# Transformer block: feed-forwards, gated dual self-attention, cross-attention, layer norms

A Trainium2 kernel in Tile, and a series of changes to it. Each change is traced through the code, then its result is given.

The kernel queues work items with `self.add` and streams the weights named by those items. Activations, and the forms that `split` prepares, are held as a high and a low float32r part, and the matmuls of `mm_tok`, `mm_pair` and `mm_sums` sum three of the four part products into PSUM. `pair_group` walks the contraction two 128-row blocks at a time: a plain step goes to `mm_pair`, and a step listed in `at` goes to `mm_sums`, which uses seven block products, four of them from precomputed forms of the activations, and collects four shared ones in `qs`. `_pairs` exchanges the two column halves of every step named in its `turned` list. Blocks with one slot per tag are reused across phases, and Tile orders every write and read by the tiles they touch.

## The inputs

The reference program's inputs, by name, type and shape:

~~~text
x: float32 [1, 256, 2048]
mem: float32 [1, 256, 2048]
ffn1_w_in: float32 [1, 2048, 11008]
ffn1_w_out: float32 [1, 5504, 2048]
ln_ffn1_g: float32 [1, 2048]
ln_ffn1_b: float32 [1, 2048]
w_in: float32 [1, 2048, 8256]
gate_bias: float32 [1, 4096]
rel_bias: float32 [1, 16, 257]
q_a_norm: float32 [1, 512]
w_q_b: float32 [1, 512, 3072]
kv_a_norm: float32 [1, 512]
w_kv_b: float32 [1, 512, 4096]
w_o_a: float32 [1, 1024, 2048]
w_o_b: float32 [1, 2048, 2048]
w_out: float32 [1, 2048, 2048]
ln_mix_g: float32 [1, 2048]
ln_mix_b: float32 [1, 2048]
mem_ln_g: float32 [1, 2048]
mem_ln_b: float32 [1, 2048]
w_xq: float32 [1, 2048, 2048]
w_xkv: float32 [1, 2048, 4096]
w_xo: float32 [1, 2048, 2048]
ln_x_g: float32 [1, 2048]
ln_x_b: float32 [1, 2048]
ffn2_w_in: float32 [1, 2048, 11008]
ffn2_w_out: float32 [1, 5504, 2048]
ln_ffn2_g: float32 [1, 2048]
ln_ffn2_b: float32 [1, 2048]
~~~

## The kernel

This version passes the check below. Parts that the changes do not touch are left out, as marked.

~~~python
import math
from contextlib import ExitStack, nullcontext
import concourse.bass as bass
import concourse.tile as tile
from concourse import mybir
from concourse.masks import make_identity
from concourse._compat import with_exitstack
F32 = mybir.dt.float32
F32R = mybir.dt.float32r
I32 = mybir.dt.int32
U16 = mybir.dt.uint16
AF = mybir.ActivationFunctionType
ALU = mybir.AluOpType
AX = mybir.AxisListType
PSUM = bass.MemoryType.PSUM
P = 128
S = 256
D = 2048
KT = D // P
D_FF = 5504
NF = D_FF // P
NG = D_FF // 512
F_SPLIT = (24, 19)
SUMS_IN = {2: ("X0", 0), 4: ("X0", 1), 6: None}
AT_FIRST = 4, 6
SUMS_OUT = ({3: ("X1", 0), 5: ("X1", 1), 7: ("X0", 0), 9: ("X0", 1)},
            {3: ("X1", 0), 5: ("X1", 1), 7: ("X0", 0)})
SUMS_YB = {4: ("T0", 0), 6: ("T0", 1), 2: None}
AT_YB = (2, 4, 6), (4, 6)
SUMS_XQ = {4: ("H5", 0), 6: ("H5", 1), 2: None}
SUMS_XV = {4: ("T3", 0), 6: ("T3", 1), 2: None}
SUMS_XO = {2: None, 4: ("H2", 0), 6: ("H2", 1)}
AT_XQ = (4, 6), (2, 4, 6)
AT_XV = (2, 4, 6), (4, 6)
SUM_HOME = ("X2", "X3"),
A_HEADS, A_DIM = 16, 64
B_HEADS, NOPE, ROPE, V_DIM = 16, 128, 64, 128
X_HEADS, X_DIM = 4, 512
LORA = 512
MAX_REL = 128
ALPHA = 2.0 ** 0.25
LN_EPS = 1e-5
RMS_EPS = 1e-6
NEG = -1e30
MAGIC = 0x5F3759DF
UNITS = 2
SOON, NEAR, LATE = 400, 100, -400
WARM = 9
HEADS = ("H4", "H5", "X2", "X3")
KEYS = ("X0", "X1", "X2", "X3")
VALUES = ("T0", "T1", "T2", "X0")
QUERIES = ("T2", "T2", "X0", "X1")
PASSES = ((0, 0), (0, 1), (1, 0))
VEC = {}
_n = 0
for _name, _w in (
    ("ln_ffn1_g", KT), ("ln_ffn1_b", KT), ("ln_mix_g", KT), ("ln_mix_b", KT),
    ("mem_ln_g", KT), ("mem_ln_b", KT), ("ln_x_g", KT), ("ln_x_b", KT),
    ("q_a_norm", 4), ("kv_a_norm", 4),
):
    VEC[_name] = (_n, _w)
    _n += _w
N_VEC = _n
GB = ["ln_ffn1", "ln_mix", "ln_x", "ln_ffn2"]
class Act:
    def __init__(self, blocks):
        self.blocks = blocks
    def both(self, kt):
        return self.blocks[kt // 4][:, kt % 4, :, :].rearrange("p a s -> p (a s)")
    def at(self, half, kt):
        return self.blocks[kt // 4][:, kt % 4, half, :]
    def blk(self, half, kt0, n):
        assert kt0 // 4 == (kt0 + n - 1) // 4
        return self.blocks[kt0 // 4][:, kt0 % 4:kt0 % 4 + n, half, :]
class Sums:
    def __init__(self, ap, tags, stage=None):
        self.ap, self.m, self.tags, self.stage = ap, ap.shape[1] // 4, tags, stage
class Kernel:
    def __init__(self, ctx, tc, t, out):
        self.tc, self.nc, self.t, self.out = tc, tc.nc, t, out
        def pool(name, bufs=1, **kw):
            return ctx.enter_context(tc.tile_pool(name=name, bufs=bufs, **kw))
# ... lines 83 to 99 left out
    def block(self, tag, shape=(P, 8, S), dt=F32):
        return self.blocks.tile(list(shape), dt, tag=tag, name=self.name(tag))
    def act(self, tags):
        return Act([self.block(g, (P, 4, 2, S), F32R) for g in tags])
    def w2(self, shape=(P, 512), dt=F32):
        return self.work.tile(list(shape), dt, tag="w2", bufs=6, name=self.name("w2"))
    def w1(self, shape=(P, S), dt=F32):
        return self.work.tile(list(shape), dt, tag="w1", bufs=6, name=self.name("w1"))
    def sm(self, tag, n, dt=F32, bufs=None):
        return self.small.tile([P, n], dt, tag=tag, name=self.name(tag), **({"bufs": bufs} if bufs else {}))
    def mm_tile(self):
        return self.ps_mm.tile([P, 512], F32, tag="mm", name=self.name("mm"))
    def at_tile(self):
        return self.ps_at.tile([P, 512], F32, tag="at", name=self.name("at"))
    def vec(self, name, j):
        return self.vecs[:, VEC[name][0] + j:VEC[name][0] + j + 1]
    def add(self, fn, *weights, held=0, prio=0):
        self.items.append((fn, weights, held, prio))
    def prio(self, offset):
        return self.tc.high_priority(offset=offset) if offset else nullcontext()
    def collect(self, build, *args):
        kept, self.items = self.items, []
        build(*args)
        got, self.items = self.items, kept
        return got
    def weave(self, main, side, prio=SOON):
        for i in range(len(main) + 1):
            for f in side.get(i, ()):
                self.add(f, prio=prio, held=main[i][2] if i < len(main) else 0)
            if i < len(main):
                self.items.append(main[i])
# ... lines 131 to 188 left out
    def weight_sums(self, raw, m, t):
# ... lines 190 to 194 left out
        return t
    def split(self, src, hi, lo):
        copied = self.nc.scalar.copy(hi, src)
        self.nc.vector.tensor_tensor(lo, src, hi.bitcast(F32), ALU.subtract)
        return copied
    def halves(self, src, hi, lo):
        n = src.shape[1]
        for c in range(0, n, 1024):
# ... lines 203 to 206 left out
        return hi, lo
    def mm_wide(self, ps, w, x, kts=range(KT), c=0):
        n = len(kts)
        hi, lo = ([v[:, c + j * P:c + (j + 1) * P] for j in range(n)] for v in w)
        for j, kt in enumerate(kts):
            self.nc.tensor.matmul(ps, hi[j], x.both(kt), start=(j == 0), stop=False)
        for j, kt in enumerate(kts):
            self.last_mm = self.nc.tensor.matmul(ps[:, :S], lo[j], x.at(0, kt), start=False, stop=(j == n - 1))
    def total(self, ps, out=None, scale=1.0):
        t = self.w1()
        if scale == 1.0:
            self.nc.scalar.copy(t, ps[:, S:])
            self.nc.vector.tensor_tensor(t if out is None else out, t, ps[:, :S], ALU.add)
        else:
            self.nc.scalar.mul(t, ps[:, S:], scale)
            self.nc.vector.scalar_tensor_tensor(t if out is None else out, ps[:, :S], scale, t, ALU.mult, ALU.add)
        return t
    def mm_tok(self, ps, tt, w, x, kts, start, stop, c=0, m=512):
        n = len(kts)
        for wi in range(2):
            for j, kt in enumerate(kts):
                for xi in range(2 - wi):
                    self.last_mm = self.nc.tensor.matmul(
                        ps, x.at(xi, kt)[:, tt * P:(tt + 1) * P], w[wi][:, j * 512 + c:j * 512 + c + m],
                        start=(start and j + wi + xi == 0), stop=(stop and j == n - 1 and wi == 1),
                    )
    def mm_pair(self, ps, w, n, x, kts, first, last):
        for wi in range(2):
            for j, kt in enumerate(kts):
                for tt in range(2):
                    for g in range(2):
                        c = (2 * j + g) * n
                        for xi in range(2 - wi):
                            self.last_mm = self.nc.tensor.matmul(
                                ps[tt, g][:, :n], x.at(xi, kt)[:, tt * P:(tt + 1) * P], w[wi][:, c:c + n],
                                start=first and j + wi + xi == 0, stop=last and j == len(kts) - 1 and wi == 1,
                            )
    def sum_forms(self, x, k, out):
# ... lines 245 to 247 left out
        (a11, a21), (a12, a22) = ((v[:, i, :P], v[:, i, P:]) for i in range(2))
        for j, (a, b, op) in enumerate(((a21, a22, ALU.subtract), (f[:, 0], a11, ALU.subtract),
                                        (a12, f[:, 1], ALU.add), (a11, a21, ALU.subtract))):
            nc.vector.tensor_tensor(f[:, j], a, b, op)
# ... lines 252 to 254 left out
        else:
            self.split(f, out[:, 0], out[:, 1])
    def forms_step(self, e, homes, c, x, fresh=True):
        def fn():
            if homes[c] is None:
                out = [self.w1((P, 2, P), F32R) for _ in range(4)]
                e[c] = [[out[j][:, a] for a in (0, 1)] for j in range(4)]
            else:
                tag, k = homes[c]
                if k == 0 and fresh or tag not in e:
                    e[tag] = self.block(tag, (P, 2, 2, 4, P), F32R)
                out = e[tag][:, k]
                e[c] = [[out[:, a, j, :] for a in (0, 1)] for j in range(4)]
            self.sum_forms(x(), 2 * c, out)
        return fn
    def mm_sums(self, ps, qs, w, m, x, forms, k, first, last):
        def plain(kt, tt):
            return [x.at(a, kt)[:, tt * P:(tt + 1) * P] for a in (0, 1)]
        n5, s2, n3, s3 = forms
        for v, parts in (
                (w[0], ((ps[0, 0], plain(k + 1, 0), 2, False),
                        (ps[0, 1], n3, 1, False),
                        (qs[0], plain(k, 0), 0, True))),
                (w[1], ((qs[1], n5, 0, True),
                        (qs[3], s3, 1, True),
                        (qs[2], s2, 2, True),
                        (ps[1, 0], plain(k + 1, 1), 3, False)))):
            for wi in range(2):
                for bank, a, c, own in parts:
                    for xi in range(2 - wi):
                        self.last_mm = self.nc.tensor.matmul(
                            bank[:, :m], a[xi], v[wi][:, c * m:(c + 1) * m],
                            start=own and first and wi + xi == 0, stop=own and last and wi == 1)
    def rsqrt(self, v, y, a):
        nc = self.nc
        nc.vector.tensor_scalar(y.bitcast(I32), v.bitcast(I32), -0.5, float(MAGIC - 2 ** 22 - 2 ** 30), ALU.mult, ALU.add)
        for _ in range(3):
            if v.shape[1] == 1:
                nc.vector.tensor_scalar(a, y, y, v, ALU.mult, ALU.mult)
# ... lines 294 to 298 left out
    def ln_begin(self, n=4):
        return self.small.tile([P, 5, 6], F32, tag="bn", name=self.name("bn"))[:, :n, :]
    def ln_piece(self, st, h, n):
        self.nc.vector.bn_stats(st[:, n, :], h[:, n * 512:(n + 1) * 512])
    def ln_scale(self, st, plain=None):
        nc = self.nc
        mv, v, y, a = (self.sm(k, n, bufs=2) for k, n in (("mv", 2), ("v", 1), ("y", 1), ("a", 1)))
        nc.vector.bn_aggr(mv, st)
        nb = self.sm("nb", 1, bufs=2)
        if plain:
            nc.vector.tensor_scalar(nb, mv[:, 0:1], -1.0, None, ALU.mult)
            plain(nb)
        nc.vector.tensor_scalar(v, mv[:, 1:2], LN_EPS, -0.5, ALU.add, ALU.mult)
        self.rsqrt(v, y, a)
        if not plain:
            self.chain = nc.vector.scalar_tensor_tensor(nb, mv[:, 0:1], -1.0, y, ALU.mult, ALU.mult)
        return mv[:, 0:1], y, nb
    def ln_T(self, h, mr, tt, ln, xT, qs=range(4)):
        nc = self.nc
        mean, r, nb = mr
        for q in qs:
# ... lines 320 to 322 left out
            else:
                nc.scalar.activation(hs, hs, AF.Identity, bias=nb, scale=r)
            ps = self.at_tile()
            with self.tc.issue_after(self.last_mm.ins):
# ... lines 327 to 342 left out
    def ln_steps(self, ln, st, x):
        def steps(tt):
            e = {}
            def scale():
                e["mr"] = self.ln_scale(st[tt])
            def quarters(qs):
                def fn():
                    if tt == 0 and qs[0] == 0:
                        x["T"] = self.act(["T0", "T1", "T2", "T3"])
                    self.ln_T(self.h[tt], e["mr"], tt, ln, x["T"], qs)
# ... lines 353 to 366 left out
    def setup(self):
# ... lines 368 to 371 left out
        self.vecs = self.const.tile([P, N_VEC], F32, name="vecs")
        self.ident = self.const.tile([P, P], F32, name="ident")
        make_identity(nc, self.ident)
        self.mask = self.const.tile([P, 3 * P], F32, name="mask")
        nc.gpsimd.memset(self.mask, 0.0)
        self.mask_out(self.mask)
        self.krope = self.const.tile([P, 2, S], F32, name="krope")
        nc.gpsimd.memset(self.krope, 0.0)
        self.h = [self.res.tile([P, D], F32, tag=f"h{i}", name=f"h{i}") for i in range(2)]
# ... lines 381 to 437 left out
    def raw_tile(self):
        return self.wraw.tile([P, 2048], F32, tag="raw", name=self.name("raw"))
    def unit(self):
        return (self.whi.tile([P, 2048], F32R, tag="hi", name=self.name("hi")),
                self.wlo.tile([P, 2048], F32R, tag="lo", name=self.name("lo")))
    def ffn(self, tag, xT, st, first=None, steps=None, late=None, before=None, tags=None):
        t = self.t
        f0 = bank = 0
        turn = None
        fx = {}
        for half, nf in enumerate(F_SPLIT):
            hid, fh, homes = Act([]), {}, SUMS_OUT[half]
            end = half == len(F_SPLIT) - 1
            form = lambda c, fh=fh, homes=homes, hid=hid: self.forms_step(fh, homes, c, lambda: hid)
            for g in range(-(-nf // 4)):
                j, n = f0 // 4 + g, min(4, nf - 4 * g)
                qs, ps = {}, {}
                if j == 2 and first is not None:
                    self.add(self.load_rest)
                if j == 0 and first is not None:
                    main, (ps, qs, fx) = [], first
                    self.add(lambda qs=qs: self.shared(qs, 512), prio=SOON)
                elif j == 0 and before:
                    main = self.collect(self.first_group, tag, xT, before, ps, fx)
                else:
                    src = t[tag + "_w_in"][j] if n == 4 else t[tag + "_w_in_r"][0]
                    main = self.collect(self.pair_group, bank, src, n * P, KT, xT, SUMS_IN, fx, ps, qs, None, SUM_HOME + ("H5",))
                if turn and n < 4:
                    turn[5] = turn.pop(6)
                self.weave(main, turn or {}, prio=0)
                for c, (home, _) in homes.items():
                    if home == "X1" and c // 2 == g - 1:
                        self.add(form(c))
                hidden, turn = self.hidden(ps, bank, g, n, hid, qs)
                self.add(hidden, prio=SOON)
                if before and 2 <= j < 6:
                    self.add(lambda q=j - 2: self.gb_apply(2, self.h, (q,)), prio=LATE)
                if j == 0 and first is not None:
                    for c in set(SUMS_IN) - set(AT_FIRST):
                        self.add(self.forms_step(fx, SUMS_IN, c, xT, False))
                bank ^= 1
            if end and late:
                self.add(lambda: setattr(self, "cut", True))
            def out(hid=hid):
                x = lambda: hid
                src = [t[tag + "_w_out"][g, :, f0 * 1024:(f0 + nf) * 1024] for g in range(2)]
                self.out_pair(bank, src[0], 0, nf, x, homes, fh, half == 0, st if end else None,
                              SUM_HOME + ("H5",) if end else SUM_HOME)
                if end:
                    self.out_proj(tag + "_w_out_r", nf, x, False, st, steps, tags, 2, cut=tags is None)
                else:
                    self.out_pair(bank ^ 1, src[1], 1, nf, x, homes, fh, half == 0, None)
            main = self.collect(out)
            side = dict(turn)
            if end and late:
                side[len(main) - 6] = [late]
            for c, (home, k) in homes.items():
                if home == "X0":
                    side[4 + 2 * k] = side.get(4 + 2 * k, []) + [form(c)]
            if not end:
                for i in range(2):
                    side[len(main) - 3 + i] = [self.forms_step(fx, SUMS_IN, tuple(SUMS_IN)[i], xT)]
            self.weave(main, side, prio=0)
            turn = None
            f0 += nf
    def out_pair(self, bank, src, g, nk, x, at, fx, scale, st, sums_in=SUM_HOME):
        nc, h = self.nc, self.h
        ps, qs = {}, {}
        def shared():
            for (tt, a), s in qs["add"].items():
                c = (2 * g + a) * 512
                hs = h[tt][:, c:c + 512]
                if scale:
                    nc.vector.scalar_tensor_tensor(hs, hs, ALPHA, s, ALU.mult, ALU.add)
                else:
                    nc.vector.tensor_tensor(hs, hs, s, ALU.add)
        def finish():
            for tt in range(2):
                for a in range(2):
                    self.finish(tt, 2 * g + a, ps[tt, a], scale and not at, st)
        self.pair_group(bank, src, 512, nk, x, at, fx, ps, qs, shared, sums_in)
        self.add(finish)
    def group_tile(self, j):
        return self.at_tile() if j % 2 else self.mm_tile()
    def group_tiles(self, j):
        return {(tt, g): self.group_tile(j) for tt in range(2) for g in range(2)}
    def pair_group(self, bank, src, n, nk, x, at, fx, ps, qs, then=None, sums_in=SUM_HOME):
        steps = -(-nk // 2)
        sums = [c for c in range(steps) if c in at]
        for c in range(steps):
            kts = range(2 * c, min(2 * c + 2, nk))
            ap = src[:, kts[0] * 2 * n:(kts[-1] + 1) * 2 * n]
            if c in at:
                def fn(w, c=c):
                    if c == sums[0]:
                        qs.update((a, self.group_tile(bank + 1)) for a in range(4))
                    self.mm_sums(ps, qs, w, n, x(), fx[c], 2 * c, c == sums[0], c == sums[-1])
                self.add(fn, Sums(ap, *sums_in))
                if c == sums[-1]:
                    self.add(lambda: self.shared(qs, n), prio=SOON)
                    if then:
                        self.add(then)
                continue
            def fn(w, c=c, kts=kts):
                if c == 0:
                    ps.update(self.group_tiles(bank))
                self.mm_pair(ps, w, n, x(), kts, c == 0, c == steps - 1)
            self.add(fn, ap)
    def shared(self, qs, n):
        nc = self.nc
        a, b, u, c = (self.w2()[:, :n] for _ in range(4))
        q = [qs[i][:, :n] for i in range(4)]
        nc.scalar.copy(a, q[0])
        nc.scalar.copy(b, q[1])
        nc.vector.tensor_tensor(u, a, q[2], ALU.add)
        nc.vector.tensor_tensor(b, b, u, ALU.subtract)
        nc.vector.tensor_tensor(u, u, q[3], ALU.add)
        nc.vector.tensor_tensor(c, b, q[3], ALU.subtract)
        qs["add"] = {(0, 0): a, (0, 1): b, (1, 0): u, (1, 1): c}
    def first_group(self, tag, xT, before, ps, fx):
        t = self.t
        kept = {}
        def part(tt, g, tags=None, held=0, keep=False, again=False):
            def fn(w=None):
                if keep:
                    kept[g] = w
                w = kept.pop(g) if again else w
                if g == 0:
                    ps[tt, 1] = self.group_tile(0)
                self.mm_tok(ps[tt, 1], tt, w, xT(), range(4 * g, 4 * g + 4), g == 0, g == 3)
            ap = t[tag + "_gate"][0, :, g * 2048:(g + 1) * 2048]
            self.add(fn, *(() if again else ((ap, tags),)), held=held)
        first = self.collect(lambda: self.skewed(
            part, (), (None, None, ("X0", "X1", "early"), ("H4", "H5"))))
        self.weave(first, dict(zip((0, 3, 4), before)))
        for g in range(4):
            def fn(w, g=g):
                for tt in range(2):
                    if g == 0:
                        ps[tt, 0] = self.group_tile(0)
                    self.mm_tok(ps[tt, 0], tt, w, xT(), range(4 * g, 4 * g + 4), g == 0, g == 3)
            self.add(fn, t[tag + "_up"][0, :, g * 2048:(g + 1) * 2048])
            if g:
                self.add(self.forms_step(fx, SUMS_IN, tuple(SUMS_IN)[g - 1], xT))
    def hidden(self, ps, j, g, n, hid, qs):
        nc = self.nc
        s, u = {}, {}
# ... lines 585 to 607 left out
        return product, {2: [send], 6: [turn]}
    def finish(self, tt, n, ps, scale, st):
        nc, h = self.nc, self.h
        hs = h[tt][:, n * 512:(n + 1) * 512]
# ... lines 612 to 615 left out
        if st is not None:
            if n == 0:
                st[tt] = self.ln_begin(5 if self.cut and tt else 4)
            self.ln_piece(st[tt], h[tt], n)
    def out_proj(self, wname, nk, x, scale, st, steps=None, tags=None, n0=0, other=False, cut=False):
        nc, t, h = self.nc, self.t, self.h
        groups = [list(range(i, min(i + 4, nk))) for i in range(0, nk, 4)]
# ... lines 623 to 625 left out
        kept = {}
        def part(n, tts, i, ps, tags=None, held=0, keep=False, again=False):
            grp = groups[i]
            def fn(w=None):
# ... lines 630 to 660 left out
        if steps is not None:
            self.skewed(lambda tt, j, **kw: part(3, (tt,), last + j, ps, **kw), steps(0), tags)
    def skewed(self, part, steps, tags=None):
        tags = tags or (None, None, ("X0", "X1", "next"), ("X2", "X3", "next"))
        held = [sum(g is None for g in tags[:j]) for j in range(5)]
# ... lines 666 to 668 left out
        self.weave(main, dict(zip((0, 3, 4), steps)))
    def softmax(self, s, spans, src=None, scale=1.0):
        nc = self.nc
        src = s if src is None else src
# ... lines 673 to 693 left out
    def join(self, s, u, n, behind=None):
        with self.tc.issue_after((behind or self.next_hi).ins):
            self.nc.scalar.copy(self.words(u, n).rearrange("p (c k) -> p k c", k=2),
                                self.words(s, n).rearrange("p (k c) -> p k c", k=2))
    def transpose_p(self, s, cols, halves=False):
        ps = self.at_tile()
        for i, c in enumerate(cols):
            self.nc.tensor.transpose(ps[:, i * P:(i + 1) * P], s[:, c:c + P], self.ident)
        if halves:
            pT = [self.w2(dt=F32R) for _ in range(2)]
            self.split(ps, *pT)
            return pT
        pT = self.w2()
        self.nc.scalar.copy(pT[:, :len(cols) * P], ps[:, :len(cols) * P])
        return pT
    def mixer(self, xT, st, steps):
        nc, t = self.nc, self.t
        SPANS = ((0, P), (P, 3 * P))
        e = self.__dict__
        va, kept, ps1 = {}, {}, {}
        def val(n, tts, g, ps, tags=None, held=0, keep=False, again=False):
            def fn(w=None):
                if keep:
                    kept[g] = w
                w = kept.pop(g) if again else w
                for tt in tts:
                    if g == 0:
                        ps[tt] = self.mm_tile()
                    self.mm_tok(ps[tt], tt, w, xT(), range(4 * g, 4 * g + 4), g == 0, g == 3)
                if g == 3:
                    if "t" not in va:
                        va["t"] = self.block("H4", (P, 2, 1024))
                    for tt in tts:
                        (nc.vector.tensor_copy if tt else nc.scalar.copy)(
                            va["t"][:, tt, n * 512:(n + 1) * 512], ps[tt])
            ap = t["w_va"][n, :, g * 2048:(g + 1) * 2048]
            self.add(fn, *(() if again else ((ap, tags),)), held=held)
        ps = {}
        first = self.collect(lambda: self.skewed(
            lambda tt, g, **kw: val(0, (tt,), g, ps, **kw), (),
            (None, None, ("H5", "H0", "early"), ("X0", "X1", "turned"))))
        a, b, c = steps(1)
        self.weave(first, {0: a, 3: b, 4: c})
        gates, fx = {}, {}
        second = self.collect(lambda: [val(1, (0, 1), g, ps1) for g in range(4)])
        self.weave(second, {1 + i: [self.forms_step(fx, SUMS_IN, c, xT)] for i, c in enumerate(SUMS_IN)}, prio=0)
        bias = {}
        def load_bias(n):
            if "t" not in bias:
                bias["t"] = self.block("X1", (P, 2, 1024))
            nc.gpsimd.dma_start(bias["t"][:, n % 2, :], t["gate_row"][n:n + 1, :].to_broadcast([P, 1024]))
        def gate(n):
            ps, qs = {}, {}
            def product():
                g = gates[n] = self.block(f"H{n}", (P, 2, 2, 512))
                for tt in range(2):
                    for a in range(2):
                        nc.vector.tensor_tensor(g[:, tt, a, :], qs["add"][tt, a], ps[tt, a], ALU.add)
                    v = g[:, tt].rearrange("p a n -> p (a n)")
                    nc.vector.tensor_tensor(v, v, bias["t"][:, n % 2, :], ALU.add)
                    nc.scalar.activation(v, v, AF.Sigmoid)
                if n < 2:
                    load_bias(n + 2)
            self.pair_group(n % 2, t["w_gate"][n], 512, KT, xT, SUMS_IN, fx, ps, qs, None, SUM_HOME + ("H5",))
            self.add(product, prio=SOON)
        self.add(lambda: [load_bias(n) for n in range(2)])
        for n in range(4):
            gate(n)
        lps, lqs = {}, {}
        def lat_scale():
            self.lat = self.block("H5", (P, 2, 2, 512))
            v, y, a = (self.sm(n, 4, bufs=1) for n in ("lv", "ly", "la"))
            for tt in range(2):
                for k in range(2):
                    l = self.lat[:, tt, k, :]
                    nc.vector.tensor_tensor(l, lqs["add"][tt, k], lps[tt, k], ALU.add)
# ... lines 770 to 779 left out
        def lat_planes():
            self.lu = self.block("X1", (P, 2, 2, 512))
            for k in range(2):
                for tt in range(2):
                    self.planes(self.lat[:, tt, k, :], self.lu[:, k, tt, :], 512)
        def lat_send(k):
            def fn():
                for tt in range(2):
                    with self.tc.issue_after(self.last_load.ins):
                        self.sent = self.send(self.lat[:, tt, k, :], self.lu[:, k, tt, :], 512)
            return fn
        def lat_join(k):
            def fn():
                if k == 0:
                    self.c = self.act(["X0", "X2"])
                for tt in range(2):
                    self.join(self.lat[:, tt, k, :], self.lu[:, k, tt, :], 512)
                v = self.lu[:, k].rearrange("p t (j c) -> p t j c", j=4)
                for j in range(4):
                    gain = self.vec(("q_a_norm", "kv_a_norm")[k], j)
                    hi, lo = (self.c.at(half, 4 * k + j).rearrange("p (t c) -> p t c", t=2) for half in (0, 1))
                    nc.scalar.mul(hi, v[:, :, j, :], gain)
                    nc.vector.scalar_tensor_tensor(lo, v[:, :, j, :], gain, hi.bitcast(F32), ALU.mult, ALU.subtract)
            return fn
        self.pair_group(0, t["w_lat"][0], 512, KT, xT, SUMS_IN, fx, lps, lqs, None, SUM_HOME + ("H5",))
        self.add(lat_scale, prio=SOON)
        self.add(lat_planes)
        def swap(dst, src, q=nc.sync):
            for b in range(4):
                q.dma_start(dst[32 * b:32 * b + 32], src[32 * (b ^ 1):32 * (b ^ 1) + 32])
# ... lines 810 to 830 left out
        oA = {}
        def a_proj(i, side=((), ())):
            def one(k):
                def fn(w):
                    ps = self.mm_tile()
                    self.mm_wide(ps, w, xT())
                    qk[i, k] = self.total(ps)
                return fn
            for k in range(2):
                self.add(one(k), t["w_qk"][i, k])
                for f in side[k]:
                    self.add(f)
        def scores(parts, spans_q):
            ps = self.at_tile()
            for c0, tt, nk in spans_q:
# ... lines 846 to 849 left out
        CAUSAL = ((0, 0, P), (P, 1, S))
# ... lines 851 to 877 left out
            def fn():
                for j in range(2):
                    with self.tc.issue_after(self.last_load.ins):
                        self.sent = self.send(sc[i, j], pt[i, j], 3 * P)
# ... lines 882 to 885 left out
            def fn():
                for j in range(2):
                    pt[i, j] = self.transpose_p(sc.pop((i, j)), (0, P, 2 * P))
# ... lines 889 to 893 left out
            def fn():
                if i == 0:
                    oA["t"] = Act([])
                if i % 4 == 0:
                    oA["t"].blocks += self.act([("H5", "X1")[i // 4]]).blocks
                ps = self.at_tile()
                for j in range(2):
                    c = (2 * i + j) * A_DIM
                    pv(ps[64 * j:64 * j + 64], lambda kt: va["t"][:, kt, c:c + A_DIM], pt.pop((i, j)))
                self.split(ps[:, :S], oA["t"].at(0, i), oA["t"].at(1, i))
# ... lines 904 to 913 left out
            def fn(w, g=g):
                if g == 0:
                    self.rt = self.block("T0")
                    self.rot = self.rotation()
                for j in range(4):
                    ps = self.mm_tile()
                    self.mm_wide(ps, w, self.c, range(4), j * 512)
                    self.total(ps, self.rt[:, 4 * g + j, :])
# ... lines 922 to 937 left out
        NA = A_HEADS // 2
# ... lines 939 to 949 left out
            def fn(w=None):
                if h % 2 == 0:
                    kept[h + 1] = w
                else:
                    w = kept.pop(h)
                for k in range(2):
                    ps = self.mm_tile()
                    c = h % 2 * 1024 + k * 512
                    self.mm_wide(ps, w, self.c, range(4 * k, 4 * k + 4), c)
                    bq[h, k] = self.total(ps)
            self.add(fn, *(() if h % 2 else (t["w_nope"][h // 2],)), held=h % 2)
        def b_scores(h, held):
            def fn():
                ps = scores([(bq.pop((h, 0)), bq.pop((h, 1))),
                             (self.rt[:, h // 2, :], self.krope[:, h % 2, :])], CAUSAL)
                s = self.w2()
                with self.prio(NEAR):
                    nc.vector.scalar_tensor_tensor(s[:, :3 * P], ps[:, :3 * P], float((NOPE + ROPE) ** -0.5),
                                                   self.mask, ALU.mult, ALU.add)
                    self.softmax(s, SPANS)
                bsc[h], bexp[h] = s, self.last_exp
            self.add(fn, held=held)
        def b_planes(h):
            def fn():
                if h in (0, 8):
                    bu["t"] = self.block(("H4", "T1")[h // 8], (P, 4, 512))
                u = self.rt.rearrange("p (a b) s -> p a (b s)", b=2)[:, h % 4, :] if h > 11 else bu["t"][:, h % 4, :]
                self.planes(bsc[h], u, 3 * P)
                bpt[h] = u
            return fn
        def b_send(h):
            def fn():
                with self.tc.issue_after(self.last_load.ins):
                    self.sent = self.send(bsc[h], bpt[h], 3 * P)
# ... lines 984 to 987 left out
            def fn():
                if h == 0:
                    oB["t"] = Act([])
                if h % 4 == 0:
                    oB["t"].blocks += self.act([("T2", "T3", "H4", "T1")[h // 4]]).blocks
                ps = self.at_tile()
                pv(ps, lambda kt: bv["t"][:, h // 4 % 2, kt, h % 4 * P:h % 4 * P + P], bpt.pop(h))
                self.split(ps[:, :S], oB["t"].at(0, h), oB["t"].at(1, h))
# ... lines 996 to 1066 left out
                def fn():
                    for tt in range(2):
                        v = gates[2 * g + n][:, tt]
                        with self.tc.issue_after(self.last_load.ins):
                            self.sent = self.send(v[:, 1, :], v[:, 0, :], 512)
                return fn
            def turn(n):
                def fn():
                    mix.blocks += self.act([("X0", "X1", "T0", "X3")[2 * g + n]]).blocks
                    for tt in range(2):
                        v = gates[2 * g + n][:, tt]
                        self.join(v[:, 1, :], v[:, 0, :], 512)
                        hi, lo = (mix.blk(a, 8 * g + 4 * n, 4)[:, :, tt * P:(tt + 1) * P] for a in (0, 1))
                        self.split(v[:, 0, :].rearrange("p (j q) -> p j q", j=4), hi, lo)
# ... lines 1081 to 1139 left out
            def fn():
                v = e["raw"][q // 2][:, q % 2 * 4:q % 2 * 4 + 4, :]
                for k, op in enumerate((ALU.subtract, ALU.mult)):
                    nc.vector.tensor_tensor(v, v, e["mr"][:, k].to_broadcast([P, 4, S]), op)
                for j in range(4):
                    kt = 4 * q + j
                    nc.scalar.activation(v[:, j, :], v[:, j, :], AF.Identity,
                                         bias=self.vec("mem_ln_b", kt), scale=self.vec("mem_ln_g", kt))
                self.split(v, e["mT"].blk(0, 4 * q, 4), e["mT"].blk(1, 4 * q, 4))
            return fn
        return {0: [load], 2: [stat(0)], 6: [stat(1)], 8: [spread], 9: [quarter(0)], 11: [quarter(1)], 13: [quarter(2)], 14: [quarter(3)]}
    def turned_norm(self, ln, st, x):
        nc, e, got = self.nc, {}, {}
        def scale(tt):
            def fn():
                if tt == 0:
                    x["T"] = self.act(["T0", "T1", "T2", "T3"])
                got[tt] = self.ln_scale(st[tt])
            return fn
        def planes(tt, q):
            def fn():
                if tt == 0:
                    e[q] = self.block(("X2", "X3", "H5", "H4")[q], (P, 2, 2, 512))
                mean, r, nb = got[tt]
                hs = self.h[tt][:, q * 512:(q + 1) * 512]
                nc.vector.tensor_scalar(hs, hs, mean, r, ALU.subtract, ALU.mult)
                with self.tc.issue_after(self.next_hi.ins):
                    self.planes(hs, e[q][:, tt, 0, :], 512)
            return fn
        def send(tt, q):
            def fn():
                v = e[q][:, tt]
                with self.tc.issue_after(self.last_load.ins):
                    self.sent = self.send(v[:, 1, :], v[:, 0, :], 512)
# ... lines 1174 to 1189 left out
    def cross(self, xT, st, norm, steps_out):
# ... lines 1191 to 1195 left out
            def fn(w):
                if j == 0:
                    k["t"] = Act([])
                if j % 4 == 0:
                    k["t"].blocks += self.act([KEYS[j // 4]]).blocks
                ps = self.at_tile() if j in (6, 7, 8, 9, 10) else self.mm_tile()
                self.mm_wide(ps, w, m())
                self.split(self.total(ps), k["t"].at(0, j), k["t"].at(1, j))
# ... lines 1204 to 1214 left out
                def fn():
                    for a in range(2):
                        with self.tc.issue_after(self.last_load.ins):
                            self.sent = self.send(qs["add"][tt, a], turned[g][:, a, tt, :], 512)
# ... lines 1219 to 1226 left out
            def fn():
                q[h] = self.act([QUERIES[h]])
                for tt in range(2):
                    with self.tc.issue_after(self.next_hi.ins):
                        self.split(turned[h // 2][:, h % 2, tt, :].rearrange("p (j c) -> p j c", j=4),
                                   *(q[h].blk(a, 0, 4)[:, :, tt * P:(tt + 1) * P] for a in (0, 1)))
# ... lines 1233 to 1264 left out
            def fn():
                with self.tc.issue_after(self.last_load.ins):
                    self.sent = self.send(sc[h], pt[h], 512)
            return fn
        def join(h):
            def fn():
                s, u = sc.pop(h), pt[h]
                self.join(s, u, 512)
                if h == 2:
                    pt["r"] = self.block("X1", (P, 2, 2, 512), F32R)
                pt[h] = [self.w2(dt=F32R) for _ in range(2)] if h < 2 else [pt["r"][:, h - 2, a, :] for a in (0, 1)]
                self.split(u.rearrange("p (t k c) -> p k t c", t=2, k=2),
                           *(a.rearrange("p (k t c) -> p k t c", t=2, k=2) for a in pt[h]))
# ... lines 1278 to 1295 left out
        gb = lambda i: lambda: self.gb_apply(1, self.h, (i,))
        def group(build, side, *args):
            got = {}
            main = self.collect(lambda: got.update(build(*args) or {}))
# ... lines 1300 to 1324 left out
    def final_steps(self, st):
        nc, t, h = self.nc, self.t, self.h
        e = {}
        def load():
# ... lines 1329 to 1332 left out
            for q in range(3):
                hs = h[1][:, q * 512:(q + 1) * 512]
                nc.vector.tensor_tensor(hs, hs, e["gb"][0][:, q * 512:(q + 1) * 512], ALU.mult)
        def put(tt, c, n, src, r):
            hs = h[tt][:, c:c + n]
            with self.tc.issue_after(e["last"].ins) if "last" in e else nullcontext():
# ... lines 1339 to 1342 left out
        def centre(nm):
# ... lines 1344 to 1354 left out
            return ps + [hs]
        def steps(tt):
            def fn():
                if tt:
# ... lines 1359 to 1373 left out
    def build(self):
# ... lines 1375 to 1380 left out
        self.ffn("ffn1", xT, st, ps0, ln[0], tags=(
            ("T0", "T1", "early"), ("T2", "T3", "early"), ("X0", "X1", "early"), ("X2", "X3", "early")))
        self.mixer(xT, st, ln[0])
        self.cross(xT, st, self.turned_norm("ln_mix", st, x), ln[2])
# ... lines 1385 to 1395 left out
def _tok(w):
    k, n = w.shape
    return w.reshape(k // P, P, n // 512, 512).transpose(2, 1, 0, 3).reshape(n // 512, P, k // P * 512)
def _pairs(u, g, n, turned):
    import numpy as np
    k, c = u.shape
    w = np.stack([m.reshape(k // P, P, c // n, n) for m in (u, g)])
    for j in range(c // n):
        for i in turned[j]:
            w[:, 2 * i:2 * i + 2, :, j] = w[::-1, 2 * i:2 * i + 2, :, j].copy()
    return w.transpose(3, 2, 1, 0, 4).reshape(c // n, P, k // P * 2 * n)
def _halves(w):
    w = w.reshape(w.shape[0], -1, 2, 512)
    return [w[:, :, i].reshape(w.shape[0], -1) for i in (0, 1)]
def _cols(v):
    return v.reshape(-1, P).T
def _layout(i):
# ... lines 1413 to 1416 left out
    r["x"] = x.reshape(2, P, D)
    r["xT"] = x.T.reshape(KT, P, S).transpose(1, 0, 2)
    r["mem"] = mem.reshape(2, P, D)
    r["memT"] = mem.T.reshape(KT, P, S).transpose(1, 0, 2)
    for f in ("ffn1", "ffn2"):
        w = a[f + "_w_in"][0]
        r[f + "_w_in"] = _pairs(
            w[:, D_FF:D_FF + NG * 512], w[:, :NG * 512], 512, [AT_FIRST] + [SUMS_IN] * (NG - 1))
        r[f + "_w_in_r"] = _pairs(
            w[:, D_FF + NG * 512:], w[:, NG * 512:D_FF], D_FF - NG * 512, [SUMS_IN])
        w = a[f + "_w_out"][0]
        at = [*SUMS_OUT[0], *(F_SPLIT[0] // 2 + c for c in SUMS_OUT[1])]
        r[f + "_w_out"] = _pairs(*_halves(w), 512, [at, at])
        r[f + "_w_out_r"] = _tok(w[F_SPLIT[0] * P:, D // 2:])
    r["ffn2_gate"] = _tok(a["ffn2_w_in"][0][:, :512])
    r["ffn2_up"] = _tok(a["ffn2_w_in"][0][:, D_FF:D_FF + 512])
    w = a["w_in"][0]
    aw = A_HEADS * A_DIM
    r["w_qk"] = np.stack([_feat(w[:, :aw]), _feat(w[:, aw:2 * aw])], 1)
    r["w_va"] = _tok(w[:, 2 * aw:3 * aw])
    c = 3 * aw
    pe = w[:, c + 2 * LORA:c + 2 * LORA + ROPE]
    r["w_lat"] = _pairs(w[:, c:c + LORA], w[:, c + LORA:c + 2 * LORA], LORA, [SUMS_IN])
    r["w_kpe"] = _feat(np.concatenate([pe, pe], 1))
    w = w[:, c + 2 * LORA + ROPE:]
    r["w_gate"] = _pairs(w[:, :D], w[:, D:], 512, [SUMS_IN] * 4)
    r["gate_row"] = a["gate_bias"][0].reshape(2, 4, 512).transpose(1, 0, 2).reshape(4, 1024)
    wq = a["w_q_b"][0].reshape(LORA, B_HEADS, NOPE + ROPE)
    wkv = a["w_kv_b"][0].reshape(LORA, B_HEADS, NOPE + V_DIM)
    nope = lambda m: _feat(m.reshape(LORA, -1))
    both = np.concatenate([nope(wq[:, :, :NOPE]), nope(wkv[:, :, :NOPE])], 2)
    r["w_nope"] = both.reshape(-1, 2, P, 2 * LORA).transpose(0, 2, 1, 3).reshape(-1, P, 4 * LORA)
    qr = _feat(wq[:, :, NOPE:].reshape(LORA, -1))
    r["w_qr"] = qr.reshape(2, 4, P, LORA).transpose(0, 2, 1, 3).reshape(2, P, 4 * LORA)
    r["w_v"] = _tok(wkv[:, :, NOPE:].reshape(LORA, -1))
    r["w_o_a"] = _pairs(*_halves(a["w_o_a"][0]), 512, [(), ()])
    r["w_o_b"] = _pairs(*_halves(a["w_o_b"][0]), 512, AT_YB)
    r["w_out"] = _pairs(*_halves(a["w_out"][0]), 512, [(), ()])
    r["w_xq"] = _pairs(*_halves(a["w_xq"][0]), 512, AT_XQ)
    r["w_xk"] = _feat(a["w_xkv"][0][:, :D])
    r["w_xv"] = _pairs(*_halves(a["w_xkv"][0][:, D:]), 512, AT_XV)
    w = a["w_xo"][0]
    r["w_xo"] = _pairs(*_halves(w[:, :D // 2]), 512, [SUMS_XO])
    r["w_xo_r"] = _tok(w[:, D // 2:])
    p, k = np.arange(P)[:, None], np.arange(S)[None, :]
    dist = np.concatenate([p - k[:, :P], p + P - k], 1)
    r["bias"] = a["rel_bias"][0][:, np.clip(dist, -MAX_REL, MAX_REL) + MAX_REL]
    r["gb"] = np.stack([np.concatenate([a[n + "_g"], a[n + "_b"]], 0) for n in GB], 0)
    r["vecs"] = np.concatenate([_cols(a[n][0]) for n in VEC], 1)
    inv = 1.0 / (np.float32(10000.0) ** (np.arange(0, ROPE, 2, dtype=np.float32) / np.float32(ROPE)))
    ang = (np.arange(S, dtype=np.float32)[:, None] * inv[None, :].astype(np.float32)).T
    cos, sin = np.cos(ang), np.sin(ang)
    r["rope"] = np.stack([np.tile(cos, (4, 1)), np.tile(np.concatenate([-sin, sin], 0), (2, 1))], 1).astype(np.float32)
    return {k: np.ascontiguousarray(v) for k, v in r.items()}
def kernel(**inputs):
    import numpy as np
    import concourse.bacc as bacc
    from concourse.bass_utils import run_bass_kernel_spmd
    arrays = _layout(inputs)
    nc = bacc.Bacc("TRN2", target_bir_lowering=False, num_devices=1)
    t = {
        k: nc.dram_tensor(k, v.shape, mybir.dt.from_np(v.dtype), kind="ExternalInput").ap()
        for k, v in arrays.items()
    }
    out = nc.dram_tensor("out", (1, S, D), F32, kind="ExternalOutput").ap()
    with tile.TileContext(nc) as tc:
        kernel_body(tc, t, out)
    r = run_bass_kernel_spmd(nc, [arrays], core_ids=[0])
    return r.results[0]["out"]
~~~

## The check

Each version is built for the chip and then run in the instruction-level simulator with its race detector on. The run must end, and the outputs must be finite and agree with the reference within bounds. A version can fail by a data race (a PSUM bank conflict among them), a semaphore race, a deadlock, NaN or inf, wrong values, a read of memory that it has not written, or a refusal by the build. The simulator fills memory that was never written with NaN and refuses most reads of bytes that still belong to an earlier tile. Tile gives a tile its slot at its first write; tiles of one tag take their slots in the order in which the code first writes them, while other ready work may be reordered; a deadlock over slots is found when the kernel is built.

## Change 1, to the kernel above

This one passes the check and is taken as given; some later changes start from it.

~~~diff
--- before.py
+++ after.py
@@ -25,8 +25,9 @@
 AT_FIRST = 4, 6
 SUMS_OUT = ({3: ("X1", 0), 5: ("X1", 1), 7: ("X0", 0), 9: ("X0", 1)},
             {3: ("X1", 0), 5: ("X1", 1), 7: ("X0", 0)})
+SUMS_MORE, ORDER_MORE = {1: ("F", 0)}, (0, 3, 2, 5, 4, 7, 6, 9, 8, 1, 10, 11)
 SUMS_YB = {4: ("T0", 0), 6: ("T0", 1), 2: None}
-AT_YB = (2, 4, 6), (4, 6)
+AT_YB = (2, 4, 6), (2, 4, 6)
 SUMS_XQ = {4: ("H5", 0), 6: ("H5", 1), 2: None}
 SUMS_XV = {4: ("T3", 0), 6: ("T3", 1), 2: None}
 SUMS_XO = {2: None, 4: ("H2", 0), 6: ("H2", 1)}
@@ -486,7 +487,7 @@
                 if end:
                     self.out_proj(tag + "_w_out_r", nf, x, False, st, steps, tags, 2, cut=tags is None)
                 else:
-                    self.out_pair(bank ^ 1, src[1], 1, nf, x, homes, fh, half == 0, None)
+                    self.out_pair(bank ^ 1, src[1], 1, nf, x, {**homes, **SUMS_MORE}, fh, True, None, order=ORDER_MORE)
             main = self.collect(out)
             side = dict(turn)
             if end and late:
@@ -495,12 +496,13 @@
                 if home == "X0":
                     side[4 + 2 * k] = side.get(4 + 2 * k, []) + [form(c)]
             if not end:
+                side[18] = [self.forms_step(fh, SUMS_MORE, 1, lambda hid=hid: hid)]
                 for i in range(2):
                     side[len(main) - 3 + i] = [self.forms_step(fx, SUMS_IN, tuple(SUMS_IN)[i], xT)]
             self.weave(main, side, prio=0)
             turn = None
             f0 += nf
-    def out_pair(self, bank, src, g, nk, x, at, fx, scale, st, sums_in=SUM_HOME):
+    def out_pair(self, bank, src, g, nk, x, at, fx, scale, st, sums_in=SUM_HOME, order=None):
         nc, h = self.nc, self.h
         ps, qs = {}, {}
         def shared():
@@ -515,16 +517,16 @@
             for tt in range(2):
                 for a in range(2):
                     self.finish(tt, 2 * g + a, ps[tt, a], scale and not at, st)
-        self.pair_group(bank, src, 512, nk, x, at, fx, ps, qs, shared, sums_in)
+        self.pair_group(bank, src, 512, nk, x, at, fx, ps, qs, shared, sums_in, order)
         self.add(finish)
     def group_tile(self, j):
         return self.at_tile() if j % 2 else self.mm_tile()
     def group_tiles(self, j):
         return {(tt, g): self.group_tile(j) for tt in range(2) for g in range(2)}
-    def pair_group(self, bank, src, n, nk, x, at, fx, ps, qs, then=None, sums_in=SUM_HOME):
-        steps = -(-nk // 2)
-        sums = [c for c in range(steps) if c in at]
-        for c in range(steps):
+    def pair_group(self, bank, src, n, nk, x, at, fx, ps, qs, then=None, sums_in=SUM_HOME, order=None):
+        order = range(-(-nk // 2)) if order is None else order
+        sums = [c for c in order if c in at]
+        for i, c in enumerate(order):
             kts = range(2 * c, min(2 * c + 2, nk))
             ap = src[:, kts[0] * 2 * n:(kts[-1] + 1) * 2 * n]
             if c in at:
@@ -538,10 +540,10 @@
                     if then:
                         self.add(then)
                 continue
-            def fn(w, c=c, kts=kts):
-                if c == 0:
+            def fn(w, i=i, kts=kts):
+                if i == 0:
                     ps.update(self.group_tiles(bank))
-                self.mm_pair(ps, w, n, x(), kts, c == 0, c == steps - 1)
+                self.mm_pair(ps, w, n, x(), kts, i == 0, i == len(order) - 1)
             self.add(fn, ap)
     def shared(self, qs, n):
         nc = self.nc
@@ -1426,7 +1428,7 @@
             w[:, D_FF + NG * 512:], w[:, NG * 512:D_FF], D_FF - NG * 512, [SUMS_IN])
         w = a[f + "_w_out"][0]
         at = [*SUMS_OUT[0], *(F_SPLIT[0] // 2 + c for c in SUMS_OUT[1])]
-        r[f + "_w_out"] = _pairs(*_halves(w), 512, [at, at])
+        r[f + "_w_out"] = _pairs(*_halves(w), 512, [at, [*at, *SUMS_MORE]])
         r[f + "_w_out_r"] = _tok(w[F_SPLIT[0] * P:, D // 2:])
     r["ffn2_gate"] = _tok(a["ffn2_w_in"][0][:, :512])
     r["ffn2_up"] = _tok(a["ffn2_w_in"][0][:, D_FF:D_FF + 512])
@@ -1473,7 +1475,7 @@
     import concourse.bacc as bacc
     from concourse.bass_utils import run_bass_kernel_spmd
     arrays = _layout(inputs)
-    nc = bacc.Bacc("TRN2", target_bir_lowering=False, num_devices=1)
+    nc = bacc.Bacc("TRN2", target_bir_lowering=False, num_devices=1, dynamic_dma_scratch_size=4096)
     t = {
         k: nc.dram_tensor(k, v.shape, mybir.dt.from_np(v.dtype), kind="ExternalInput").ap()
         for k, v in arrays.items()
~~~

## Change 2, on top of change 1

~~~diff
--- before.py
+++ after.py
@@ -24,10 +24,10 @@
 SUMS_IN = {2: ("X0", 0), 4: ("X0", 1), 6: None}
 AT_FIRST = 4, 6
 SUMS_OUT = ({3: ("X1", 0), 5: ("X1", 1), 7: ("X0", 0), 9: ("X0", 1)},
-            {3: ("X1", 0), 5: ("X1", 1), 7: ("X0", 0)})
-SUMS_MORE, ORDER_MORE = {1: ("F", 0)}, (0, 3, 2, 5, 4, 7, 6, 9, 8, 1, 10, 11)
+            {3: ("X1", 0), 5: ("X1", 1), 7: ("X0", 0), 1: ("X0", 1)})
+ORDER_END = (0, 2, 3, 4, 5, 6, 7, 8, 1, 9)
 SUMS_YB = {4: ("T0", 0), 6: ("T0", 1), 2: None}
-AT_YB = (2, 4, 6), (2, 4, 6)
+AT_YB = (2, 4, 6), (4, 6)
 SUMS_XQ = {4: ("H5", 0), 6: ("H5", 1), 2: None}
 SUMS_XV = {4: ("T3", 0), 6: ("T3", 1), 2: None}
 SUMS_XO = {2: None, 4: ("H2", 0), 6: ("H2", 1)}
@@ -483,11 +483,11 @@
                 x = lambda: hid
                 src = [t[tag + "_w_out"][g, :, f0 * 1024:(f0 + nf) * 1024] for g in range(2)]
                 self.out_pair(bank, src[0], 0, nf, x, homes, fh, half == 0, st if end else None,
-                              SUM_HOME + ("H5",) if end else SUM_HOME)
+                              SUM_HOME + ("H5",) if end else SUM_HOME, ORDER_END if end else None)
                 if end:
                     self.out_proj(tag + "_w_out_r", nf, x, False, st, steps, tags, 2, cut=tags is None)
                 else:
-                    self.out_pair(bank ^ 1, src[1], 1, nf, x, {**homes, **SUMS_MORE}, fh, True, None, order=ORDER_MORE)
+                    self.out_pair(bank ^ 1, src[1], 1, nf, x, homes, fh, half == 0, None)
             main = self.collect(out)
             side = dict(turn)
             if end and late:
@@ -496,7 +496,6 @@
                 if home == "X0":
                     side[4 + 2 * k] = side.get(4 + 2 * k, []) + [form(c)]
             if not end:
-                side[18] = [self.forms_step(fh, SUMS_MORE, 1, lambda hid=hid: hid)]
                 for i in range(2):
                     side[len(main) - 3 + i] = [self.forms_step(fx, SUMS_IN, tuple(SUMS_IN)[i], xT)]
             self.weave(main, side, prio=0)
@@ -1428,7 +1427,7 @@
             w[:, D_FF + NG * 512:], w[:, NG * 512:D_FF], D_FF - NG * 512, [SUMS_IN])
         w = a[f + "_w_out"][0]
         at = [*SUMS_OUT[0], *(F_SPLIT[0] // 2 + c for c in SUMS_OUT[1])]
-        r[f + "_w_out"] = _pairs(*_halves(w), 512, [at, [*at, *SUMS_MORE]])
+        r[f + "_w_out"] = _pairs(*_halves(w), 512, [at, at])
         r[f + "_w_out_r"] = _tok(w[F_SPLIT[0] * P:, D // 2:])
     r["ffn2_gate"] = _tok(a["ffn2_w_in"][0][:, :512])
     r["ffn2_up"] = _tok(a["ffn2_w_in"][0][:, D_FF:D_FF + 512])
@@ -1475,7 +1474,7 @@
     import concourse.bacc as bacc
     from concourse.bass_utils import run_bass_kernel_spmd
     arrays = _layout(inputs)
-    nc = bacc.Bacc("TRN2", target_bir_lowering=False, num_devices=1, dynamic_dma_scratch_size=4096)
+    nc = bacc.Bacc("TRN2", target_bir_lowering=False, num_devices=1, dynamic_dma_scratch_size=1024)
     t = {
         k: nc.dram_tensor(k, v.shape, mybir.dt.from_np(v.dtype), kind="ExternalInput").ap()
         for k, v in arrays.items()
~~~

The change drops SUMS_MORE, restores AT_YB, makes step 1 of the second half's first output group a sums step homed in X0 under ORDER_END, and sets a 1024-byte DMA scratch. Two things are to be checked: whether X0's second slot holds step 1's forms until mm_sums reads them, before X0's next tile, and whether every gpsimd DMA's descriptors fit the smaller scratch.

The second half has `nf` 19, so 10 steps, all named once in ORDER_END; step 7 is item 6 and step 1 is item 8. `side[4 + 2 * k]` places `form(7)` before item 4, where `k == 0` opens X0, and `form(1)` before item 6, where X0 is already in `fh` and slice 1 is written. `mm_sums` reads slice 0 at item 6 and slice 1 at item 8. The next X0 tile belongs to the closing `skewed` of `out_proj`, queued after `finish` at item 12, and it waits for the forms' last reader. The half begins at step 12, and `at` now holds 13, so these columns are turned. `qs` runs from step 3 to step 1, `ps` from step 0 to step 9. Step 8, now item 7, still follows the `turn` that `hidden` returns for item 6.

`load_bias` holds the only gpsimd DMA among the printed lines, a transfer to 128 partitions. The Trainium skill's DMA page counts 9 descriptors per engine and side for such a shape, 144 over 16 engines. A ring over 16 partitions of 1024 bytes holds about 1000 descriptors of 16 bytes, against 576 for all four loads. `swap` defaults to `nc.sync`.

Verdict: it passes the check.

Result: the version passed the check.

## Change 3, on top of change 1

~~~diff
--- before.py
+++ after.py
@@ -1428,7 +1428,7 @@
             w[:, D_FF + NG * 512:], w[:, NG * 512:D_FF], D_FF - NG * 512, [SUMS_IN])
         w = a[f + "_w_out"][0]
         at = [*SUMS_OUT[0], *(F_SPLIT[0] // 2 + c for c in SUMS_OUT[1])]
-        r[f + "_w_out"] = _pairs(*_halves(w), 512, [at, [*at, *SUMS_MORE]])
+        r[f + "_w_out"] = _pairs(*_halves(w), 512, [at, at])
         r[f + "_w_out_r"] = _tok(w[F_SPLIT[0] * P:, D // 2:])
     r["ffn2_gate"] = _tok(a["ffn2_w_in"][0][:, :512])
     r["ffn2_up"] = _tok(a["ffn2_w_in"][0][:, D_FF:D_FF + 512])
~~~

The change lays out both column groups of the two _w_out arrays with the same list of turned steps, leaving SUMS_MORE out of the second. Two things are to be checked: whether every step that the second out_pair gives to mm_sums finds its column halves in the order it expects, and whether every step given to mm_pair finds its halves unturned.

The second `out_pair` of the first half receives `{**homes, **SUMS_MORE}`, so its sums steps are 3, 5, 7, 9 and 1. The layout list `at` is 3, 5, 7, 9, 15, 17, 19, and it now serves both column groups. Steps 3, 5, 7 and 9 find their halves turned. Step 1, rows 256 to 511, keeps columns 1024–1535 first and 1536–2047 second. `mm_sums` takes no argument that tells it the order, and it treats step 1 as it treats the four turned steps. An unturned step therefore looks to it like a weight with its halves exchanged: the products of columns 1536–2047 go to the `a` = 0 results and those of 1024–1535 to `a` = 1.

`mm_pair` receives 0, 2, 4, 6, 8, 10 and 11, none of them in the list, so these halves are in natural order. The other groups agree with the list too. Step 1's contribution, 256 of the half's 3072 hidden rows, still enters `h` through `shared` and `finish` in the wrong columns, in both feed-forwards. Every wait and slot stays satisfied, and the numbers are wrong.

Verdict: it gives wrong values.

Result: the version gave wrong values.

~~~text
output 0 (1, 256, 2048): relative error 5.825e-01 (under 2e-2 is asked for); farthest at (0, 123, 1362): -18.163352966308594 for 15.119036674499512
~~~

## Change 4, on top of change 2

~~~diff
--- before.py
+++ after.py
@@ -24,8 +24,9 @@
 SUMS_IN = {2: ("X0", 0), 4: ("X0", 1), 6: None}
 AT_FIRST = 4, 6
 SUMS_OUT = ({3: ("X1", 0), 5: ("X1", 1), 7: ("X0", 0), 9: ("X0", 1)},
-            {3: ("X1", 0), 5: ("X1", 1), 7: ("X0", 0), 1: ("X0", 1)})
-ORDER_END = (0, 2, 3, 4, 5, 6, 7, 8, 1, 9)
+            {3: ("X1", 0), 5: ("X1", 1), 7: ("X0", 0)})
+SUMS_GATE, AT_GATE = {**SUMS_IN, 5: ("F", 0)}, ((2, 4, 5, 6), (2, 4, 5, 6), (2, 4, 6), (2, 4, 6))
+ORDER_GATE = (0, 2, 1, 4, 5, 3, 6, 7)
 SUMS_YB = {4: ("T0", 0), 6: ("T0", 1), 2: None}
 AT_YB = (2, 4, 6), (4, 6)
 SUMS_XQ = {4: ("H5", 0), 6: ("H5", 1), 2: None}
@@ -268,18 +269,19 @@
                 e[c] = [[out[:, a, j, :] for a in (0, 1)] for j in range(4)]
             self.sum_forms(x(), 2 * c, out)
         return fn
-    def mm_sums(self, ps, qs, w, m, x, forms, k, first, last):
+    def mm_sums(self, ps, qs, w, m, x, forms, k, first, last, close=False):
         def plain(kt, tt):
             return [x.at(a, kt)[:, tt * P:(tt + 1) * P] for a in (0, 1)]
         n5, s2, n3, s3 = forms
-        for v, parts in (
-                (w[0], ((ps[0, 0], plain(k + 1, 0), 2, False),
-                        (ps[0, 1], n3, 1, False),
-                        (qs[0], plain(k, 0), 0, True))),
-                (w[1], ((qs[1], n5, 0, True),
-                        (qs[3], s3, 1, True),
-                        (qs[2], s2, 2, True),
-                        (ps[1, 0], plain(k + 1, 1), 3, False)))):
+        halves = (
+            (w[0], ((ps[0, 0], plain(k + 1, 0), 2, False),
+                    (ps[0, 1], n3, 1, False),
+                    (qs[0], plain(k, 0), 0, True))),
+            (w[1], ((qs[1], n5, 0, True),
+                    (qs[3], s3, 1, True),
+                    (qs[2], s2, 2, True),
+                    (ps[1, 0], plain(k + 1, 1), 3, False))))
+        for v, parts in halves[::-1] if close else halves:
             for wi in range(2):
                 for bank, a, c, own in parts:
                     for xi in range(2 - wi):
@@ -483,7 +485,7 @@
                 x = lambda: hid
                 src = [t[tag + "_w_out"][g, :, f0 * 1024:(f0 + nf) * 1024] for g in range(2)]
                 self.out_pair(bank, src[0], 0, nf, x, homes, fh, half == 0, st if end else None,
-                              SUM_HOME + ("H5",) if end else SUM_HOME, ORDER_END if end else None)
+                              SUM_HOME + ("H5",) if end else SUM_HOME)
                 if end:
                     self.out_proj(tag + "_w_out_r", nf, x, False, st, steps, tags, 2, cut=tags is None)
                 else:
@@ -501,7 +503,7 @@
             self.weave(main, side, prio=0)
             turn = None
             f0 += nf
-    def out_pair(self, bank, src, g, nk, x, at, fx, scale, st, sums_in=SUM_HOME, order=None):
+    def out_pair(self, bank, src, g, nk, x, at, fx, scale, st, sums_in=SUM_HOME):
         nc, h = self.nc, self.h
         ps, qs = {}, {}
         def shared():
@@ -516,7 +518,7 @@
             for tt in range(2):
                 for a in range(2):
                     self.finish(tt, 2 * g + a, ps[tt, a], scale and not at, st)
-        self.pair_group(bank, src, 512, nk, x, at, fx, ps, qs, shared, sums_in, order)
+        self.pair_group(bank, src, 512, nk, x, at, fx, ps, qs, shared, sums_in)
         self.add(finish)
     def group_tile(self, j):
         return self.at_tile() if j % 2 else self.mm_tile()
@@ -529,10 +531,11 @@
             kts = range(2 * c, min(2 * c + 2, nk))
             ap = src[:, kts[0] * 2 * n:(kts[-1] + 1) * 2 * n]
             if c in at:
-                def fn(w, c=c):
+                close = i + 1 < len(order) and order[i + 1] in at
+                def fn(w, c=c, close=close):
                     if c == sums[0]:
                         qs.update((a, self.group_tile(bank + 1)) for a in range(4))
-                    self.mm_sums(ps, qs, w, n, x(), fx[c], 2 * c, c == sums[0], c == sums[-1])
+                    self.mm_sums(ps, qs, w, n, x(), fx[c], 2 * c, c == sums[0], c == sums[-1], close)
                 self.add(fn, Sums(ap, *sums_in))
                 if c == sums[-1]:
                     self.add(lambda: self.shared(qs, n), prio=SOON)
@@ -737,7 +740,7 @@
         self.weave(first, {0: a, 3: b, 4: c})
         gates, fx = {}, {}
         second = self.collect(lambda: [val(1, (0, 1), g, ps1) for g in range(4)])
-        self.weave(second, {1 + i: [self.forms_step(fx, SUMS_IN, c, xT)] for i, c in enumerate(SUMS_IN)}, prio=0)
+        self.weave(second, {1 + i: [self.forms_step(fx, SUMS_GATE, c, xT)] for i, c in enumerate(SUMS_GATE)}, prio=0)
         bias = {}
         def load_bias(n):
             if "t" not in bias:
@@ -1440,7 +1443,7 @@
     r["w_lat"] = _pairs(w[:, c:c + LORA], w[:, c + LORA:c + 2 * LORA], LORA, [SUMS_IN])
     r["w_kpe"] = _feat(np.concatenate([pe, pe], 1))
     w = w[:, c + 2 * LORA + ROPE:]
-    r["w_gate"] = _pairs(w[:, :D], w[:, D:], 512, [SUMS_IN] * 4)
+    r["w_gate"] = _pairs(w[:, :D], w[:, D:], 512, AT_GATE)
     r["gate_row"] = a["gate_bias"][0].reshape(2, 4, 512).transpose(1, 0, 2).reshape(4, 1024)
     wq = a["w_q_b"][0].reshape(LORA, B_HEADS, NOPE + ROPE)
     wkv = a["w_kv_b"][0].reshape(LORA, B_HEADS, NOPE + V_DIM)
@@ -1474,7 +1477,7 @@
     import concourse.bacc as bacc
     from concourse.bass_utils import run_bass_kernel_spmd
     arrays = _layout(inputs)
-    nc = bacc.Bacc("TRN2", target_bir_lowering=False, num_devices=1, dynamic_dma_scratch_size=1024)
+    nc = bacc.Bacc("TRN2", target_bir_lowering=False, num_devices=1, dynamic_dma_scratch_size=8192)
     t = {
         k: nc.dram_tensor(k, v.shape, mybir.dt.from_np(v.dtype), kind="ExternalInput").ap()
         for k, v in arrays.items()
~~~

The change removes ORDER_END and its extra step, builds gate forms from SUMS_GATE with step 5 in F, lays out w_gate by AT_GATE, lets mm_sums reverse its halves, and sets an 8192-byte scratch. Two things are to be checked: whether reversed halves keep each qs bank's start and stop on its first and last matmul, and whether the steps gate passes to pair_group match AT_GATE.

Each `qs` bank occurs in one entry of one half in `mm_sums`: `qs[0]` under `w[0]`, the other three under `w[1]`. Per step a bank gets three matmuls, start on `wi + xi == 0` of the first sums step and stop on `wi == 1` of the last. Exchanging the halves moves no matmul within its bank, so start and stop stay first and last. In the gate groups the set is 2, 4, 6 with `order` equal to `range(8)`, no two neighbours, so `close` is False anyway.

`_layout` turns w_gate by AT_GATE, which lists 2, 4, 5, 6 for column groups 0 and 1. `gate` still hands `SUMS_IN` to `pair_group` and gives no order. Step 5 is outside that set, so it goes to `mm_pair`, which adds block `2 * j + g` to `ps[tt, g]` as if the halves were in natural order. For contraction rows 1280 to 1535, `ps[tt, 0]` collects the second gate's columns and `ps[tt, 1]` the first's. The forms in F are never read by these groups. `product` then puts the crossed sums through the sigmoid, so `gates[0]` and `gates[1]` are wrong, and the output with them.

Verdict: it gives wrong values.

Result: the version gave wrong values.

~~~text
output 0 (1, 256, 2048): relative error 5.096e-01 (under 2e-2 is asked for); farthest at (0, 210, 289): -12.233831405639648 for 13.585392951965332
~~~
